# A change to a kernel

A Trainium2 kernel in Tile. Each change is traced through the code before it is run; then its result is given, and at the end why.

## The inputs

From the reference program:

~~~python
D_MODEL = 2048
BATCH = 1
SEQ = 512
DEPTH = 1
EXPAND = 2
D_MIX = EXPAND * D_MODEL
N_GROUPS = 4
GROUP = D_MIX // N_GROUPS
RWKV_HEAD = 64
RWKV_HEADS = GROUP // RWKV_HEAD
RWKV_LORA_W = 64
RWKV_LORA_A = 64
RWKV_GN_EPS = 64e-5
FOX_HEAD = 64
FOX_HEADS = GROUP // FOX_HEAD
GDN_HEAD = 128
GDN_HEADS = GROUP // GDN_HEAD
GDN_CONV = 4
GDN_CHUNK = 64
DIFF_HEAD = 64
DIFF_HEADS = GROUP // (2 * DIFF_HEAD)
Q_BLOCK = 128
NORM_EPS = 1e-6
N_RWKV = 3 * GROUP + RWKV_LORA_W + RWKV_LORA_A
N_FOX = 3 * GROUP + FOX_HEADS
N_GDN = 3 * GROUP + 2 * GDN_HEADS
N_DIFF = 3 * GROUP
N_IN = N_RWKV + N_FOX + N_GDN + N_DIFF + D_MIX
kernel_name = 'hybrid_rwkv7_fox_gdn_diff_block'
_first_inputs = setup_inputs
_narrow_inputs = setup_inputs
~~~

The reference program's inputs, by name, type and shape:

~~~text
x: float32 [1, 512, 2048]
norm_g: float32 [1, 2048]
w_in: float32 [1, 2048, 16544]
w_out: float32 [1, 4096, 2048]
rwkv_mu: float32 [1, 3200]
rwkv_w0: float32 [1, 1024]
rwkv_w_up: float32 [1, 64, 1024]
rwkv_a0: float32 [1, 1024]
rwkv_a_up: float32 [1, 64, 1024]
rwkv_k_k: float32 [1, 1024]
rwkv_k_a: float32 [1, 1024]
rwkv_r_k: float32 [1, 16, 64]
rwkv_ln_g: float32 [1, 1024]
rwkv_ln_b: float32 [1, 1024]
fox_q_g: float32 [1, 64]
fox_k_g: float32 [1, 64]
fox_f_b: float32 [1, 16]
gdn_conv: float32 [1, 4, 3072]
gdn_a_log: float32 [1, 8]
gdn_dt_bias: float32 [1, 8]
gdn_norm_g: float32 [1, 128]
diff_q_g: float32 [1, 64]
diff_k_g: float32 [1, 64]
diff_lq1: float32 [1, 64]
diff_lk1: float32 [1, 64]
diff_lq2: float32 [1, 64]
diff_lk2: float32 [1, 64]
diff_subln_g: float32 [1, 128]
~~~

## The kernel

This version passes the check below. Parts that the changes do not touch are left out, as marked.

~~~python
import heapq
import math
from contextlib import ExitStack
import concourse.bass as bass
import concourse.tile as tile
from concourse import mybir
from concourse._compat import with_exitstack
from concourse.masks import make_identity
F32 = mybir.dt.float32
F32R = mybir.dt.float32r
BF16 = mybir.dt.bfloat16
I32 = mybir.dt.int32
AF = mybir.ActivationFunctionType
ALU = mybir.AluOpType
AX = mybir.AxisListType
PSUM = bass.MemoryType.PSUM
DRAM = bass.MemoryType.DRAM
P = 128
T = 512
NT = T // P
D = 2048
KT = D // P
G = 1024
NJ = G // P
C = 64
NCH = T // C
MT = 4 * NJ
# ... lines 28 to 33 left out
BIG = 1.0e30
SLACK = 1.2
PRIO_CHAIN = 0
PRIO_W = 1_000_000
PRIO_EVAC = 2_000_000
PRIO_MIX = 4_000_000
PRIO_FILL = 6_000_000
PRIO_GEMM = 8_000_000
@with_exitstack
def hybrid_kernel(ctx: ExitStack, tc: tile.TileContext, ins, out, steps=tuple(range(NJ)), ydbg=None, tail=True):
    nc = tc.nc
    TT = nc.vector.tensor_tensor
    TS = nc.vector.tensor_scalar
    STT = nc.vector.scalar_tensor_tensor
    ACT = nc.scalar.activation
    pe = [0.0]
    def MM(o, a, b, **kw):
        n, m = math.prod(b.shape[1:]), math.prod(a.shape[1:])
        if a.dtype == F32:
            pe[0] += 4 * max(n, m, 32) / 2400
        else:
            pe[0] += max(n, 256 if a.dtype == F32R else 128) / 2400
        return nc.tensor.matmul(o, a, b, **kw)
    def transpose(o, a):
        pe[0] += 0.108
        return nc.tensor.transpose(o, a, ident)
    prio = {}
    def band(base):
        for b, (lo, hi) in list(prio.items()):
            if band.cur == b:
                prio[b] = (lo, tc.cur_priority)
        band.cur = base
        tc.cur_priority = prio.setdefault(base, (base, base))[1]
# ... lines 67 to 70 left out
    cp = ctx.enter_context(tc.tile_pool(name="cp", bufs=1))
    wp = ctx.enter_context(tc.tile_pool(name="wp", bufs=1))
    dr = ctx.enter_context(tc.tile_pool(name="dr", bufs=1, space=DRAM))
    pa = ctx.enter_context(tc.tile_pool(name="pa", bufs=1, space=PSUM))
# ... lines 75 to 77 left out
    def bank(tag, name, hold):
        n = len(banks[tag])
        held[name] = tag, taken[tag] % n
        banks[tag][taken[tag] % n] = pe[0] + SLACK * hold
        taken[tag] += 1
        return pa.tile([P, T], F32, name=name, tag=tag, bufs=n)
    def release(name, wait):
        tag, i = held[name]
        banks[tag][i] = pe[0] + SLACK * wait
    def free(tag, n=1):
        while True:
            b = banks[tag]
            t = max(b[(taken[tag] + i) % len(b)] for i in range(n))
            if t <= pe[0]:
                return
            yield min(t - pe[0], 1.0)
# ... lines 94 to 97 left out
    def until(*what):
        while what not in done:
            yield 0.5
    def pacc(name):
        return bank("acc", name, 0.0)
    def psc(name, hold=2.0):
        return bank("sc", name, hold)
    def ptr(name, hold=2.0):
        return bank("tr", name, hold)
    def ppo(name, hold=2.0):
        return bank("po", name, hold)
    hp_cm = tc.tile_pool(name="hp", bufs=1, side="right")
    hp = hp_cm.__enter__()
    xp_cm = tc.tile_pool(name="xp", bufs=1)
    mp = xp_cm.__enter__()
    band(PRIO_W)
    ident = cp.tile([P, P], F32, name="ident")
    make_identity(nc, ident)
    identb = cp.tile([P, P], BF16, name="identb")
    nc.vector.tensor_copy(identb, ident)
    def rsqrt_in(src, y, q, h):
        TS(y.bitcast(I32), src.bitcast(I32), 1, None, op0=ALU.logical_shift_right)
        TS(y.bitcast(I32), y.bitcast(I32), -1.0, float(0x5F3759DF), op0=ALU.mult, op1=ALU.add)
        TS(h, src, -0.5, None, op0=ALU.mult)
        for _ in range(3):
            TT(q, y, y, op=ALU.mult)
            TT(q, q, h, op=ALU.mult)
            STT(y, q, 1.5, y, op0=ALU.add, op1=ALU.mult)
    def rsqrt(pool, src, n, user, j):
        y, q, h = [pool.tile([P, n], F32, name=f"{v}_{user}{j}", tag=f"{v}_{user}", bufs=1)
                   for v in ("rsy", "rsq", "rsh")]
        rsqrt_in(src, y, q, h)
        return y
    w_in_v = w_in.rearrange("(k p) n -> p k n", p=P)
    def load_tm(wr, part, ca, cb):
        wv = wr.rearrange("p (k n) -> p k n", n=256)
        ks = slice(part * 4, part * 4 + 4)
        nc.sync.dma_start(wv[:, :, 0:P], w_in_v[:, ks, ca:ca + P])
        nc.sync.dma_start(wv[:, :, P:256], w_in_v[:, ks, cb:cb + P])
    def mm_tm(accs, t, part, wh, wl, ks=range(4)):
        o = accs[t // 2][:, (t % 2) * 256:(t % 2) * 256 + 256]
        ts_ = slice(t * P, (t + 1) * P)
        for k4 in ks:
            k = part * 4 + k4
            sl = slice(k4 * 256, (k4 + 1) * 256)
            MM(o, hh[:, k, ts_], wh[:, sl], start=(k == 0 and t % 2 == 0), stop=False)
            MM(o, hl[:, k, ts_], wh[:, sl], start=False, stop=False)
            MM(o, hh[:, k, ts_], wl[:, sl], start=False, stop=(k == KT - 1 and t % 2 == 1))
    hh = hp.tile([P, KT, T], F32R, name="hh")
    hl = hp.tile([P, KT, T], F32R, name="hl")
    xs = [mp.tile([P, D], F32, name=f"x{t}") for t in range(NT)]
    gB = mp.tile([P, D], F32, name="gB")
    w0 = []
    def load_x(t):
        nc.sync.dma_start(xs[t], x[t * P:(t + 1) * P, :])
    load_x(0)
    nc.scalar.dma_start(gB, ins["norm_g"].to_broadcast([P, D]))
    load_x(1)
    for part in range(4):
        wr = wp.tile([P, 1024], F32, name=f"w0r{part}", tag="wr", bufs=2) if part < 2 else \
            mp.tile([P, 1024], F32, name=f"w0r{part}")
        load_tm(wr, part, FOX0 + 2 * G, DIFF0 + 2 * G)
        w0.append((wr, mp.tile([P, 1024], F32R, name=f"w0h{part}"), mp.tile([P, 1024], F32R, name=f"w0l{part}")))
# ... lines 161 to 163 left out
    ssx = mp.tile([P, NT], F32, name="ssx")
    for t in range(NT):
        band(PRIO_W)
        sq = mp.tile([P, D], F32, name=f"xsq{t}", tag="xsq", bufs=1)
        ACT(sq, xs[t], AF.Square, accum_out=ssx[:, t:t + 1])
        st = mp.tile([P, 4], F32, name=f"xst{t}", tag="xst", bufs=1)
        TS(st[:, 0:1], ssx[:, t:t + 1], 1.0 / D, 1e-6, op0=ALU.mult, op1=ALU.add)
        rsqrt_in(*[st[:, i:i + 1] for i in range(4)])
        for q in range(4):
            fs = slice(q * T, (q + 1) * T)
            STT(xs[t][:, fs], xs[t][:, fs], st[:, 1:2], gB[:, fs], op0=ALU.mult, op1=ALU.mult)
            ph = bank(("sc", "cr", "sc", "cg")[q], f"ph{t}_{q}", 0.0)
            for i in range(4):
# ... lines 177 to 180 left out
            nc.scalar.copy(dst, phv)
            TT(hl[:, 4 * q:4 * q + 4, t * P:(t + 1) * P], phv, dst.bitcast(F32), op=ALU.subtract)
        for part in range(4):
            wr, wh, wl = w0[part]
            if t == 0:
                band(PRIO_W)
                nc.scalar.copy(wh, wr)
                nc.gpsimd.tensor_tensor(wl, wr, wh.bitcast(F32), op=ALU.subtract)
            band(PRIO_GEMM)
            mm_tm(accs0, t, part, wh, wl)
    band(PRIO_W)
    ones = cp.tile([P, P], F32, name="ones")
    nc.gpsimd.memset(ones, 1.0)
    tri = cp.tile([P, P], F32, name="tri")
    nc.gpsimd.affine_select(out=tri, in_=ones, pattern=[[1, P]], compare_op=ALU.is_ge,
                            fill=0.0, base=0, channel_multiplier=-1)
    sgt = cp.tile([P, P], F32, name="sgt")
    nc.gpsimd.affine_select(out=sgt, in_=ones, pattern=[[-1, P]], compare_op=ALU.is_gt,
                            fill=0.0, base=0, channel_multiplier=1)
    zb = mp.tile([P, P], BF16, name="zb")
    nc.gpsimd.memset(zb, 0.0)
    negm_q = cp.tile([P, P], BF16, name="negm_q")
    nc.gpsimd.affine_select(out=negm_q, in_=zb, pattern=[[-1, P]], compare_op=ALU.is_ge,
                            fill=-BIG, base=0, channel_multiplier=1)
    negm_t = cp.tile([P, P], BF16, name="negm_t")
    nc.gpsimd.affine_select(out=negm_t, in_=zb, pattern=[[1, P]], compare_op=ALU.is_ge,
                            fill=-BIG, base=0, channel_multiplier=-1)
    mask2 = cp.tile([P, P], F32, name="mask2")
# ... lines 209 to 214 left out
    bones = cp.tile([P, P], F32, name="bones")
# ... lines 216 to 218 left out
    scanm = cp.tile([P, T], BF16, name="scanm")
    nc.gpsimd.memset(scanm, 1.0)
    nc.gpsimd.memset(scanm.rearrange("p (c t) -> p c t", t=C)[:, :, 0:1], 0.0)
    al = cp.tile([P, T], F32, name="al")
    disti = mp.tile([P, T], I32, name="disti")
# ... lines 224 to 228 left out
    mp_cm = tc.tile_pool(name="mp", bufs=1)
    mp = mp_cm.__enter__()
    lcp_cm = tc.tile_pool(name="lcp", bufs=1, side="right")
    lcp = lcp_cm.__enter__()
    wcount = [0]
    WN = 1024
    def wsplit(wr, n=WN):
        wh = wp.tile([P, WN], F32R, name=f"wh{wcount[0]}", tag="wh", bufs=3)
        wcount[0] += 1
        wl = wp.tile([P, WN], F32R, name=f"wl{wcount[0]}", tag="wl", bufs=3)
        nc.scalar.copy(wh[:, 0:n], wr[:, 0:n])
        TT(wl[:, 0:n], wr[:, 0:n], wh[:, 0:n].bitcast(F32), op=ALU.subtract)
        return wh, wl
    def wtile():
        return wp.tile([P, WN], F32, name=f"wr{wcount[0]}", tag="wr", bufs=2)
# ... lines 244 to 280 left out
            if part == 3:
                yield need
                band(PRIO_EVAC)
                evac(b, accs[b])
    ydr = [dr.tile([P, T], F32, name=f"ydr{m}") for m in range(MT)]
    def put_y(m, y):
        nc.sync.dma_start(ydr[m], y)
        if ydbg is not None:
            nc.sync.dma_start(ydbg[m], y)
    def mix(acc, i, dst):
        ACT(dst, acc, AF.Copy, scale=omu[:, i:i + 1])
        STT(dst[:, 1:T], acc[:, 0:T - 1], vec("rwkv_mu", i), dst[:, 1:T], op0=ALU.mult, op1=ALU.add)
    stage = wtile()
    rows1, rows2 = stage[:, 0:P], stage[:, P:2 * P]
    lq = stage[:, 2 * P:4 * P].rearrange("p (i f) -> p i f", f=C)
    lprod = stage[:, 4 * P:5 * P].rearrange("p (i f) -> p i f", f=C)
    nc.vector.memset(stage[:, 0:2 * P], 1.0)
    at = {}
    r = 0
    for name, n in (("rwkv_mu", 25), ("rwkv_w0", 8), ("rwkv_a0", 8), ("rwkv_k_k", 8), ("rwkv_k_a", 8),
                    ("rwkv_r_k", 8), ("rwkv_ln_g", 8), ("rwkv_ln_b", 8),
                    ("diff_subln_g", 1), ("gdn_norm_g", 1)):
        src = ins[name][0]
        if name == "rwkv_r_k":
            src = src.rearrange("h d -> (h d)")
        nc.sync.dma_start(rows1[r:r + n, :], src.rearrange("(n p) -> n p", p=P))
        at[name] = r
        r += n
    nc.sync.dma_start(rows2[0:96, :], ins["gdn_conv"][0].rearrange("k (n p) -> (k n) p", p=P))
    gains = ("fox_q_g", "fox_k_g", "diff_q_g", "diff_k_g")
    for i, name in enumerate(gains):
        nc.sync.dma_start(rows2[96 + i:97 + i, :].rearrange("p (h f) -> p h f", f=C),
                          ins[name][0:1, :].unsqueeze(1).to_broadcast([1, 2, C]))
    vec1 = cp.tile([P, P], F32, name="vec1")
    vec2 = cp.tile([P, P], F32, name="vec2")
    omu = cp.tile([P, 25], F32, name="omu")
    w0h = cp.tile([P, 16], F32, name="w0h")
    ka2 = cp.tile([P, 16], F32, name="ka2")
    gain = cp.tile([P, 4], F32, name="gain")
    sub8 = cp.tile([P, 1], F32, name="sub8")
    ls = cp.tile([P, 2], F32, name="ls")
    nlam = cp.tile([P, 1], F32, name="nlam")
    lo = cp.tile([P, T], F32, name="lo")
    fold = cp.tile([C, 32], F32, name="fold")
    beta = cp.tile([P, NT, 8], F32, name="beta")
    gg = cp.tile([P, NT * 8], F32, name="gg")
    gcs = cp.tile([P, NT * 8], F32, name="gcs")
    cdr = dr.tile([16, T], F32, name="cdr")
    gcd = dr.tile([NT, 8, P], F32, name="gcd")
    eg = cp.tile([P, 3, NT, 8], F32, name="eg")
    eg_neg = cp.tile([P, NT, 8], F32, name="eg_neg")
    alog = cp.tile([P, 8], F32, name="alog")
    nc.sync.dma_start(alog, ins["gdn_a_log"].to_broadcast([P, 8]))
    fbias = cp.tile([P, 24], F32, name="fbias")
    nc.sync.dma_start(fbias[:, 0:16], ins["fox_f_b"].to_broadcast([P, 16]))
    nc.sync.dma_start(fbias[:, 16:24], ins["gdn_dt_bias"].to_broadcast([P, 8]))
    for i, name in enumerate(("diff_lq1", "diff_lk1", "diff_lq2", "diff_lk2")):
        nc.sync.dma_start(lq[:, i, :], ins[name].to_broadcast([P, C]))
    def vec(name, i=0):
        return vec1[:, at[name] + i:at[name] + i + 1]
    def convw(tap, n):
        return vec2[:, tap * 24 + n:tap * 24 + n + 1]
    def constants():
        pv = ptr("pv")
        transpose(pv[:, 0:P], rows1)
        transpose(pv[:, P:2 * P], rows2)
        nc.vector.tensor_copy(vec1, pv[:, 0:P])
        nc.vector.tensor_copy(vec2, pv[:, P:2 * P])
        TS(omu, vec1[:, at["rwkv_mu"]:at["rwkv_mu"] + 25], -1.0, 1.0, op0=ALU.mult, op1=ALU.add)
        TS(w0h, vec1[:, at["rwkv_w0"]:at["rwkv_w0"] + 16], 0.5, None, op0=ALU.mult)
        TS(ka2[:, 0:8], vec1[:, at["rwkv_k_a"]:at["rwkv_k_a"] + 8], 0.5, None, op0=ALU.mult)
        TS(ka2[:, 8:16], ka2[:, 0:8], -1.0, 1.0, op0=ALU.mult, op1=ALU.add)
        nc.vector.tensor_copy(gain, vec2[:, 96:100])
        for i in (0, 2):
            TS(gain[:, i:i + 1], gain[:, i:i + 1], C ** -0.5, None, op0=ALU.mult)
        TS(sub8, vec("diff_subln_g"), 0.8, None, op0=ALU.mult)
        TT(lprod, lq[:, 0::2, :], lq[:, 1::2, :], op=ALU.mult)
        nc.vector.tensor_reduce(ls, lprod, axis=AX.X, op=ALU.add)
        ACT(ls, ls, AF.Exp)
        TT(nlam, ls[:, 1:2], ls[:, 0:1], op=ALU.subtract)
        TS(nlam, nlam, -(0.8 - 0.6 * math.exp(0.0)), None, op0=ALU.add)
    def gates_gemm():
        band(PRIO_W)
        wr = wtile()
        wv = wr[:, 0:512].rearrange("p (k n) -> p k n", n=32)
        nc.sync.dma_start(wv[:, :, 0:16], w_in_v[:, :, FOX0 + 3 * G:FOX0 + 3 * G + 16])
        nc.sync.dma_start(wv[:, :, 16:32], w_in_v[:, :, GDN0 + 3 * G:GDN0 + 3 * G + 16])
        whl = wp.tile([P, WN], F32R, name="whl", tag="wh", bufs=3)
        whv = whl.rearrange("p (k s n) -> p k s n", s=2, n=32)
        nc.scalar.copy(whv[:, :, 0, :], wv)
        TT(whv[:, :, 1, :], wv, whv[:, :, 0, :].bitcast(F32), op=ALU.subtract)
        band(PRIO_GEMM)
        acc_g = pacc("acc_gates")
        for k in range(KT):
            band(PRIO_GEMM)
            sl = slice(k * C, (k + 1) * C)
            MM(acc_g[0:C, :], whl[:, sl], hh[:, k, :], start=(k == 0), stop=False)
            MM(acc_g[0:C, :], whl[:, sl], hl[:, k, :], start=False, stop=(k == KT - 1))
            yield
        return acc_g
    def gates(fab0):
        pf = ptr("pf")
        for t in range(NT):
            MM(pf[:, t * 32:(t + 1) * 32], fab0[:, t * P:(t + 1) * P], fold, start=True, stop=True)
        fab = mp.tile([P, NT, 32], F32, name="fab", tag="at", bufs=4)
        pfv = pf[:, 0:128].rearrange("p (t n) -> p t n", n=32)
        TT(fab[:, :, 0:24], pfv[:, :, 0:24], fbias.unsqueeze(1).to_broadcast([P, NT, 24]), op=ALU.add)
        ACT(beta, pfv[:, :, 24:32], AF.Tanh, scale=0.5)
        TS(beta, beta, 0.5, 0.5, op0=ALU.mult, op1=ALU.add)
        fa = fab[:, :, 0:24]
        e1 = mp.tile([P, NT, 24], F32, name="e1", tag="at", bufs=4)
        STT(e1, fa, -1.0, fa, op0=ALU.mult, op1=ALU.min)
        ACT(e1, e1, AF.Exp)
        e2 = mp.tile([P, NT, 24], F32, name="e2", tag="at", bufs=4)
        TS(e2, e1, 2.0, None, op0=ALU.add)
        nc.vector.reciprocal(e2, e2)
        TT(e1, e1, e2, op=ALU.mult)
        s2 = mp.tile([P, NT, 24], F32, name="s2", tag="tmp", bufs=2)
        TT(s2, e1, e1, op=ALU.mult)
        TS(e2, s2, 1.0 / 17, None, op0=ALU.mult)
        for kk in range(7, 0, -1):
            STT(e2, e2, 1.0 / (2 * kk + 1), s2, op0=ALU.add, op1=ALU.mult)
        STT(e2, e2, 1.0, e1, op0=ALU.add, op1=ALU.mult)
        lf = mp.tile([P, NT, 24], F32, name="lf", tag="at", bufs=4)
        TS(lf[:, :, 0:16], fa[:, :, 0:16], 0.0, None, op0=ALU.min)
        STT(lf[:, :, 0:16], e2[:, :, 0:16], -2.0, lf[:, :, 0:16], op0=ALU.mult, op1=ALU.add)
        TS(lf[:, :, 16:24], fa[:, :, 16:24], 0.0, None, op0=ALU.max)
        STT(lf[:, :, 16:24], e2[:, :, 16:24], 2.0, lf[:, :, 16:24], op0=ALU.mult, op1=ALU.add)
        ACT(alog, alog, AF.Exp)
        STT(lf[:, :, 16:24], lf[:, :, 16:24], -1.0, alog.unsqueeze(1).to_broadcast([P, NT, 8]),
            op0=ALU.mult, op1=ALU.mult)
        lf_c = mp.tile([P, NT, 16], F32, name="lf_c", tag="at", bufs=4)
        nc.vector.tensor_copy(lf_c, lf[:, :, 0:16])
        nc.vector.tensor_copy(gg.rearrange("p (t h) -> p t h", h=8), lf[:, :, 16:24])
        yield 7.0
        yield from free("tr")
        pcs = ptr("pcs", 1.0e9)
        for t in range(NT):
            o = pcs[:, t * 16:(t + 1) * 16]
            for s in range(t):
                MM(o, ones, lf_c[:, s, :], start=(s == 0), stop=False)
            MM(o, tri, lf_c[:, t, :], start=(t == 0), stop=True)
        for i, m in enumerate((tri, sgt, ones)):
            MM(pcs[:, 64 + 32 * i:96 + 32 * i], m, gg, start=True, stop=True)
        nc.vector.tensor_copy(gcs, pcs[:, 64:96])
        cf = mp.tile([P, NT, 16], F32, name="cf", tag="at", bufs=4)
        nc.vector.tensor_copy(cf, pcs[:, 0:64].rearrange("p (t h) -> p t h", h=16))
        yield 1.2
        yield from free("sc")
        pct = psc("pct")
        for t in range(NT):
            MM(pct[0:16, t * P:(t + 1) * P], cf[:, t, :], ident, start=True, stop=True)
        MM(pct[32:64, 0:P], gcs, ident, start=True, stop=True)
        gct = mp.tile([C, P], F32, name="gct", tag="at", bufs=4)
        nc.vector.tensor_copy(gct[32:64], pct[32:64, 0:P])
        nc.gpsimd.dma_start(gcd.rearrange("t h s -> (t h) s"), gct[32:64])
        ncf = mp.tile([16, T], F32, name="ncf", tag="at", bufs=4)
        ACT(ncf, pct[0:16, :], AF.Copy, scale=-1.0)
        nc.scalar.dma_start(cdr, ncf)
        ACT(eg, pcs[:, 64:160].rearrange("p (i t h) -> p i t h", i=3, h=8), AF.Exp)
        TS(eg_neg, eg[:, 0], -1.0, None, op0=ALU.mult)
        release("pcs", 2.0)
        done.add(("gates",)); print("AT",round(pe[0]),("gates",))
    c1 = 0.5 * math.exp(-0.5)
    def rwkv_evac(j, i, acc):
        s = "rkv"[i]
        if s == "v":
            t = mp.tile([P, T], F32, name=f"rw_{s}{j}", tag="bon", bufs=2)
        else:
            t = lcp.tile([P, T], F32, name=f"rw_{s}{j}", tag="lc", bufs=8)
        mix(acc, 8 * i + j, t)
        return t
    def rwkv_local(j, res, st):
        rm, km, vm = res["r"], res["k"], res["v"]
        js = slice(j * P, (j + 1) * P)
        lw_up = res["up"]
        yield from until("solved", j - 1)
        yield from free("sc", 2)
        pw = psc(f"pw{j}", 2.5)
        MM(pw, lw_up[0:C, :], lo[0:C, :], start=True, stop=True)
        pw2 = psc(f"pa{j}", 2.5)
        MM(pw2, lw_up[C:P, :], lo[C:P, :], start=True, stop=True)
        lw = lcp.tile([P, T], F32, name=f"lw{j}", tag="lc", bufs=8)
        ACT(lw, pw, AF.Tanh, scale=0.5, bias=w0h[:, j:j + 1])
        ta = lcp.tile([P, T], F32, name=f"ta{j}", tag="lc", bufs=8)
        ACT(ta, pw2, AF.Tanh, scale=0.5, bias=w0h[:, 8 + j:9 + j])
        TS(lw, lw, -c1, -c1, op0=ALU.mult, op1=ALU.add)
        yield 1.2
# ... lines 469 to 472 left out
        E1 = lcp.tile([P, NCH, C + 1], F32, name=f"E1_{j}", tag="lc", bufs=8)
        nc.gpsimd.memset(E1[:, :, 0:1], 1.0)
        ACT(E1[:, :, 1:C + 1], lwv, AF.Exp)
        Wc = mp.tile([P, NCH], F32, name=f"Wc{j}", tag="Wc", bufs=2)
        nc.gpsimd.tensor_copy(Wc, E1[:, :, C])
        E2 = lcp.tile([P, T], F32, name=f"E2_{j}", tag="lc", bufs=8)
        ACT(E2, lw, AF.Exp, scale=-1.0)
        yield 1.2
        kk = lcp.tile([P, T], F32, name=f"kk{j}", tag="lc", bufs=8)
        ACT(kk, km, AF.Copy, scale=vec("rwkv_k_k", j))
        cv = lambda t: t.rearrange("p (c t) -> p c t", t=C)
        BK = mp.tile([P, NCH, 2, C], F32, name=f"BK{j}", tag="BK", bufs=1)
        t1 = lcp.tile([P, T], F32, name=f"t1_{j}", tag="lc", bufs=8)
        STT(t1, ta, 1.0, E2, op0=ALU.add, op1=ALU.mult)
        STT(BK[:, :, 0, :], cv(t1), -0.5, cv(kk), op0=ALU.mult, op1=ALU.mult)
        TS(ta, ta, ka2[:, j:j + 1], ka2[:, 8 + j:9 + j], op0=ALU.mult, op1=ALU.add)
        TT(ta, ta, km, op=ALU.mult)
        ACT(km, km, AF.Square, scale=vec("rwkv_k_k", j))
        TT(BK[:, :, 1, :], cv(ta), cv(E2), op=ALU.mult)
        STT(ta, rm, vec("rwkv_r_k", j), ta, op0=ALU.mult, op1=ALU.mult)
        yield 5.0
        yield from free("tr")
# ... lines 495 to 497 left out
        nr = mp.tile([P, NT, 2], F32, name=f"nr{j}", tag="nr", bufs=1)
        TS(nr, pn[:, 0:8].rearrange("p (t h) -> p t h", h=2), 1e-6, None, op0=ALU.add)
        nc.vector.reciprocal(nr, nr)
        NV = mp.tile([P, NCH, 2], F32, name=f"NV{j}", tag="NV", bufs=2)
# ... lines 502 to 506 left out
        blk = dr.tile([NB, 32, 32], F32, name=f"blk{j}", tag="blk", bufs=2)
        st.update(AR=AR, ET=ET, BKt=BKt, ZV=ZV, W=Wc, bon=vm, blk=blk)
        for q in range(2):
            yield from until("rwkv_half", j - 1, q)
            qs = slice(4 * q, 4 * q + 4)
            A_ = mp.tile([P, 4, 2, C], F32, name=f"AR{j}_{q}", tag=f"AR{q}", bufs=1)
# ... lines 513 to 516 left out
            E_ = mp.tile([P, 4, 2, P], F32, name=f"ET{j}_{q}", tag=f"ET{q}", bufs=1)
# ... lines 518 to 523 left out
            for i in range(4):
                for h in range(2):
                    STT(E_[:, i, h, :], pse[h][:, i * P:(i + 1) * P], NV[:, 4 * q + i, h:h + 1], mask2,
                        op0=ALU.mult, op1=ALU.mult)
            for h in range(2):
                rs = slice(32 * h, 32 * h + 32)
                b0 = 16 * h + 8 * q
                nc.gpsimd.dma_start(blk[b0:b0 + 8].rearrange("c s t -> s c t"),
                                    E_[rs, :, :, rs].rearrange("p c h t -> p (c h) t"))
            AR.append(A_)
            ET.append(E_)
# ... lines 535 to 537 left out
            B_ = mp.tile([P, 4, 2, C], F32, name=f"BKt{j}_{q}", tag=f"BKt{q}", bufs=1)
# ... lines 539 to 542 left out
            TT(B_.rearrange("p c h t -> p (c h) t"), pt.rearrange("p (g t) -> p g t", t=C),
               NV[:, qs].rearrange("p c h -> p (c h)").unsqueeze(2).to_broadcast([P, 8, C]), op=ALU.mult)
            BKt.append(B_)
            if q:
# ... lines 547 to 552 left out
        for q in range(2):
            Z_ = mp.tile([P, 4, P], F32, name=f"ZV{j}_{q}", tag=f"ZV{q}", bufs=1)
# ... lines 555 to 560 left out
        MM(pb, bones, ta, start=True, stop=True)
        TT(vm, pb, vm, op=ALU.mult)
        done.add(("rwkv_local", j)); print("AT",round(pe[0]),("rwkv_local", j))
    def rwkv_chain(j, st, XT):
        yt = mp.tile([P, NT, P], F32, name=f"yt{j}", tag="yt", bufs=1)
        Sb = mp.tile([P, P], F32, name=f"Sb{j}", tag="Sb", bufs=1)
        nc.gpsimd.memset(Sb, 0.0)
        Wc = st["W"]
        for c in range(NCH):
            AR, ET, BKt, ZV = (st[n][c // 4][:, c % 4] for n in ("AR", "ET", "BKt", "ZV"))
            X = XT[c // 4][:, 2 * (c % 4):2 * (c % 4) + 2]
# ... lines 572 to 579 left out
            rs = mp.tile([C, P], F32, name=f"rs{j}_{c}", tag="rs", bufs=1)
            band(PRIO_CHAIN)
            nc.vector.tensor_copy(rs, ps[0:C, 0:P])
            band(PRIO_MIX)
            for h in range(2):
                hs = slice(h * C, (h + 1) * C)
                MM(ps[0:C, P + h * C:P + (h + 1) * C], X[:, h, :], rs[:, hs], start=True, stop=True)
            yield 1.4
            band(PRIO_CHAIN)
# ... lines 589 to 593 left out
            if c < NCH - 1:
                MM(ps[:, 2 * P:3 * P], BKt.rearrange("p h t -> p (h t)"), ZV, start=True, stop=True)
                band(PRIO_CHAIN)
                W = Wc[:, c:c + 1]
                tS = mp.tile([P, C], F32, name=f"tS{j}_{c}", tag="tS", bufs=1)
# ... lines 599 to 602 left out
                for h in range(2):
                    hs = slice(h * C, (h + 1) * C)
                    o = ps[hs, 2 * P + h * C:2 * P + (h + 1) * C]
                    if c:
                        STT(Sb[hs, hs], o, W[hs, :], tS[hs, :], op0=ALU.mult, op1=ALU.add)
                    else:
                        TS(Sb[hs, hs], o, W[hs, :], None, op0=ALU.mult)
# ... lines 610 to 615 left out
        mu = mp.tile([P, 8], F32, name=f"gm{j}", tag="gm", bufs=1)
        nc.vector.tensor_reduce(mu, yg, axis=AX.X, op=ALU.add)
        TS(mu, mu, 1.0 / C, None, op0=ALU.mult)
        TT(yg, yg, mu.unsqueeze(2).to_broadcast([P, 8, C]), op=ALU.subtract)
        sq = mp.tile([P, T], F32, name=f"ysq{j}", tag="tmp", bufs=2)
        ACT(sq, yt.rearrange("p t f -> p (t f)"), AF.Square)
# ... lines 622 to 624 left out
        rs_ = rsqrt(mp, mu, 8, "gn", j)
        TT(yg, yg, rs_.unsqueeze(2).to_broadcast([P, 8, C]), op=ALU.mult)
        yield 8.0
        yield from free("tr")
        pt = ptr(f"pY{j}")
        for t in range(NT):
            transpose(pt[:, t * P:(t + 1) * P], yt[:, t, :])
        y = mp.tile([P, T], F32, name=f"yr{j}", tag="tmp", bufs=2)
        ACT(y, pt, AF.Identity, scale=vec("rwkv_ln_g", j), bias=vec("rwkv_ln_b", j))
        TT(y, y, st["bon"], op=ALU.add)
        put_y(j, y)
        done.add(("bonus", j)); print("AT",round(pe[0]),("bonus", j))
    def gdn_evac(j, i, acc):
        s = "qkv"[i]
        n = 8 * i + j
        if s == "v":
            a = mp.tile([P, T], F32, name=f"gc_{s}{j}", tag="gc_v", bufs=1)
        else:
            a = mp.tile([P, T], F32, name=f"gc_{s}{j}", tag=f"gc_{s}", bufs=1)
        ACT(a, acc, AF.Copy, scale=convw(3, n))
        for d in (1, 2, 3):
            STT(a[:, d:T], acc[:, 0:T - d], convw(3 - d, n), a[:, d:T], op0=ALU.mult, op1=ALU.add)
        return a
    def gdn_silu(j, s, a):
        t = mp.tile([P, T], F32, name=f"gt_{s}{j}", tag="tmp", bufs=2)
        ACT(t, a, AF.Tanh, scale=0.5)
        STT(a, t, 1.0, a, op0=ALU.add, op1=ALU.mult)
    def gdn_sums(j, s, pt):
        sq = mp.tile([P, T], F32, name=f"gsq{s}{j}", tag="tmp", bufs=2)
        ss = mp.tile([P, NT], F32, name=f"gss{s}{j}", tag="gss", bufs=2)
        ACT(sq, pt, AF.Square)
        nc.vector.tensor_reduce(ss, sq.rearrange("p (t f) -> p t f", f=P), axis=AX.X, op=ALU.add)
        TS(ss, ss, 4e-6, None, op0=ALU.add)
        return ss
    def gdn_transposed(j, s, a):
        pt = ptr(f"pg{s}{j}", 3.0)
        for t in range(NT):
            transpose(pt[:, t * P:(t + 1) * P], a[:, t * P:(t + 1) * P])
        return pt
    def gdn_local(j, res):
        yield from until("gdn_chain", j - 1)
        GA = mp.tile([P, NT, 2, P], F32, name=f"GA{j}", tag="GA", bufs=1)
        Dm = GA[:, :, 1, :]
        nc.gpsimd.dma_start(Dm, gcd[:, j, :].unsqueeze(0).to_broadcast([P, NT, P]))
        gdn_silu(j, "v", res["v"])
        yield 2.5
        for c in range(NT):
            STT(Dm[:, c], Dm[:, c], gcs[:, c * 8 + j:c * 8 + j + 1], negm_t, op0=ALU.subtract, op1=ALU.add)
        ACT(Dm, Dm, AF.Exp)
        yield from until("gk", j)
        k2 = res["k"]
        gdn_silu(j, "k", k2)
        yield 7.0
        yield from free("tr")
        pt = gdn_transposed(j, "k", k2)
        KTs = mp.tile([P, NT, P], F32, name=f"KTs{j}", tag="KTs", bufs=1)
        nc.scalar.copy(KTs.rearrange("p t f -> p (t f)"), pt)
        ssk = gdn_sums(j, "k", pt)
        rk = rsqrt(mp, ssk, 4, "gk", j)
        sc = mp.tile([P, 4, NT], F32, name=f"gsc{j}", tag="gsc", bufs=2)
        nb, ks, vn_s, cq = sc[:, 0, :], sc[:, 1, :], sc[:, 2, :], sc[:, 3, :]
        TT(nb, rk, rk, op=ALU.mult)
        TT(nb, nb, beta[:, :, j], op=ALU.mult)
        TT(ks, nb, eg[:, 1, :, j], op=ALU.mult)
        TS(nb, nb, -1.0, None, op0=ALU.mult)
        STT(vn_s, ssk, 0.5, rk, op0=ALU.mult, op1=ALU.mult)
        TT(KTs, KTs, ks.unsqueeze(2).to_broadcast([P, NT, P]), op=ALU.mult)
        yield 5.0
        yield from until("gdn_out", j - 1)
        yield from free("tr")
        pt = gdn_transposed(j, "v", res["v"])
        vn = mp.tile([P, NT, P], F32, name=f"vn{j}", tag="vn", bufs=1)
        TT(vn, pt.rearrange("p (t f) -> p t f", f=P), vn_s.unsqueeze(2).to_broadcast([P, NT, P]), op=ALU.mult)
        yield from until("gq", j)
        q2 = res["q"]
        gdn_silu(j, "q", q2)
        yield 8.0
        for q in range(2):
            yield from free("sc")
            ps = psc(f"pK{j}_{q}", 2.5)
            for c in (2 * q, 2 * q + 1):
                cs = slice(c * P, (c + 1) * P)
                o = ps[:, (c % 2) * 256:(c % 2) * 256 + 256]
                MM(o[:, 0:P], k2[:, cs], k2[:, cs], start=True, stop=True)
                MM(o[:, P:2 * P], k2[:, cs], q2[:, cs], start=True, stop=True)
            for c in (2 * q, 2 * q + 1):
                o = ps[:, (c % 2) * 256:(c % 2) * 256 + 256]
                STT(GA[:, c], o.rearrange("p (i f) -> p i f", f=P), nb[:, c:c + 1],
                    GA[:, c, 1, :].unsqueeze(1).to_broadcast([P, 2, P]), op0=ALU.mult, op1=ALU.mult)
        return dict(q2=q2, k2=k2, KTs=KTs, vn=vn, GA=GA, cq=cq)
    def gdn_norms(j, q2, cq):
        yield from free("tr")
        rq = rsqrt(mp, gdn_sums(j, "q", gdn_transposed(j, "q", q2)), 4, "gq", j)
        TS(cq, rq, P ** -0.5, None, op0=ALU.mult)
    def gdn_chain(j, st, XG):
        q2, k2, KTs, vn, GA, cq = (st[n] for n in ("q2", "k2", "KTs", "vn", "GA", "cq"))
        ot = vn
        S = mp.tile([P, P], F32, name=f"Sg{j}", tag="Sg", bufs=1)
        for c in range(NT):
# ... lines 724 to 726 left out
            if c:
                MM(ps[:, 0:P], k2[:, cs], S, start=True, stop=True)
                MM(ps[:, P:2 * P], q2[:, cs], S, start=True, stop=True)
                rs = mp.tile([P, P], F32, name=f"grs{j}_{c}", tag="gs", bufs=4)
                band(PRIO_CHAIN)
                STT(rs, ps[:, 0:P], eg_neg[:, c, j:j + 1], vn[:, c, :], op0=ALU.mult, op1=ALU.add)
                band(PRIO_MIX)
            else:
                rs = vn[:, 0, :]
            yield 2.4
            MM(ps[:, 2 * P:3 * P], XG[:, c, :], rs, start=True, stop=True)
            Y = mp.tile([P, P], F32, name=f"gY{j}_{c}", tag="gs", bufs=4)
            band(PRIO_CHAIN)
# ... lines 740 to 745 left out
            if c < NT - 1:
                band(PRIO_CHAIN)
                if c:
                    STT(S, S, eg[:, 2, c, j:j + 1], ps[:, 0:P], op0=ALU.mult, op1=ALU.add)
                else:
                    nc.vector.tensor_copy(S, ps[:, 0:P])
                band(PRIO_MIX)
            if c:
                ACT(ot[:, c, :], ps[:, P:2 * P], AF.Copy, scale=eg[:, 0, c, j:j + 1])
                TT(ot[:, c, :], ot[:, c, :], ps[:, 3 * P:4 * P], op=ALU.subtract)
            else:
                TS(ot[:, c, :], ps[:, 3 * P:4 * P], -1.0, None, op0=ALU.mult)
            release(f"pG{j}_{c}", 3.0)
        done.add(("gdn_chain", j)); print("AT",round(pe[0]),("gdn_chain", j))
        sq = mp.tile([P, T], F32, name=f"osq{j}", tag="tmp", bufs=2)
        ACT(sq, ot.rearrange("p t f -> p (t f)"), AF.Square)
        so = mp.tile([P, NT], F32, name=f"gso{j}", tag="gso", bufs=2)
        nc.vector.tensor_reduce(so, sq.rearrange("p (t f) -> p t f", f=P), axis=AX.X, op=ALU.add)
        TT(so, so, cq, op=ALU.mult)
        TT(so, so, cq, op=ALU.mult)
# ... lines 766 to 769 left out
        TT(rr, rr, cq, op=ALU.mult)
        TT(ot, ot, rr.unsqueeze(2).to_broadcast([P, NT, P]), op=ALU.mult)
        yield 5.0
        yield from free("tr")
# ... lines 774 to 776 left out
        y = mp.tile([P, T], F32, name=f"yg{j}", tag="tmp", bufs=2)
# ... lines 778 to 780 left out
    NB = 48
    def inverses(j, ET, GA, blk, start_rwkv):
        for q in range(4):
            rs = slice(32 * q, 32 * q + 32)
            nc.gpsimd.dma_start(blk[32 + 4 * q:36 + 4 * q].rearrange("c s t -> s c t"), GA[rs, :, 0, rs])
        yield from until("BK", j)
        A = mp.tile([112, 32, 32], F32, name=f"bA{j}", tag="BK", bufs=1)
# ... lines 788 to 792 left out
        X = lcp.tile([112, 16, 32], F32, name=f"bX{j}", tag="lc", bufs=8)
# ... lines 794 to 797 left out
        pr = lcp.tile([112, 512], F32, name=f"bP{j}", tag="lc", bufs=8)
        for t in range(1, 32):
            band(PRIO_FILL)
            n, w = (t + 1) // 2, t + 1
            pv_ = pr[:, 0:n * w].rearrange("p (a b) -> p a b", b=w)
            TT(pv_, X[:, 0:n, 0:w], A[:, 0:w, t].unsqueeze(1).to_broadcast([112, n, w]), op=ALU.mult)
            nc.vector.tensor_reduce(X[:, 0:n, t], pv_, axis=AX.X, op=ALU.add)
            if t % 4 == 0:
                yield 2.4 + 0.06 * t
        xb = dr.tile([NB, 16, 2, 32], F32, name=f"xb{j}", tag="xb", bufs=2)
# ... lines 808 to 812 left out
        XT = [t[0:C, :, 0:C] for t in ETf]
        for q in range(2):
            for h in range(2):
                rs = slice(32 * h, 32 * h + 32)
                b0 = 16 * h + 8 * q
                nc.gpsimd.dma_start(XT[q][rs, :, rs], xb[b0:b0 + 8].rearrange("c s t -> s c t"))
        XG = GA[:, :, 0, :]
        for q in range(4):
            rs = slice(32 * q, 32 * q + 32)
            nc.gpsimd.dma_start(XG[rs, :, rs], xb[32 + 4 * q:36 + 4 * q].rearrange("c s t -> s c t"))
        yield 14.5
        yield from until("rwkv_local", j)
        XN = lcp.tile([P, 16, 32], F32, name=f"XN{j}", tag="lc", bufs=8)
        for q in range(2):
            nc.vector.transpose(XN[0:32, 8 * q:8 * q + 8], XT[q][0:32, :, 0:32])
        XNg = mp.tile([P, 4, 32], F32, name=f"XNg{j}", tag="gs", bufs=4)
        for b in range(2):
            rs = slice(64 * b, 64 * b + 32)
            nc.vector.transpose(XNg[rs], XG[rs, :, rs])
        yield 2.0
        yield from free("sc")
# ... lines 834 to 836 left out
        Gs = lcp.tile([P, 16, 32], F32, name=f"Gs{j}", tag="lc", bufs=8)
# ... lines 838 to 854 left out
        Gg = mp.tile([P, NT, 32], F32, name=f"Gg{j}", tag="gs", bufs=4)
# ... lines 856 to 859 left out
        XL = lcp.tile([C, NT, C], F32, name=f"XL{j}", tag="lc", bufs=8)
# ... lines 861 to 880 left out
        G2 = lcp.tile([P, NT, C], F32, name=f"G2{j}", tag="lc", bufs=8)
# ... lines 882 to 887 left out
    def qk_evac(j, kind):
        tiles = []
        def evac(b, acc):
            if b == 0:
                tiles.extend(mp.tile([P, NT, P], F32, name=f"{s}a{kind}{j}", tag="qa", bufs=2) for s in "qk")
                tiles.append(mp.tile([P, 16], F32, name=f"ss{kind}{j}", tag="ss", bufs=2))
            qa, ka, ss = tiles
            av = acc.rearrange("p (t s f) -> p t s f", t=2, s=2)
            sq = mp.tile([P, T], F32, name=f"sq{kind}{j}_{b}", tag="tmp", bufs=2)
            ACT(sq, acc, AF.Square)
            for s, dst in enumerate((qa, ka)):
                nc.scalar.copy(dst[:, 2 * b:2 * b + 2, :], av[:, :, s])
            nc.vector.tensor_reduce(ss[:, 8 * b:8 * b + 8], sq.rearrange("p (g f) -> p g f", f=C),
                                    axis=AX.X, op=ALU.add)
        return tiles, evac
    def qk_heads(j, ev, kind):
        qa, ka, ss = ev
        gi = 0 if kind == "fox" else 2
        TS(ss, ss, 1.0 / C, 1e-6, op0=ALU.mult, op1=ALU.add)
        rs = rsqrt(mp, ss, 16, "qk", f"{kind}{j}")
        yield 3.0
        rv = rs.rearrange("p (t s h) -> p t s h", t=NT, s=2)
        for s, dst in enumerate((qa, ka)):
            dv = dst.rearrange("p t (h f) -> p t h f", f=C)
            TT(dv, dv, rv[:, :, s].unsqueeze(3).to_broadcast([P, NT, 2, C]), op=ALU.mult)
        yield 1.2
        QS = mp.tile([P, 2, T], F32R, name=f"QS{kind}{j}", tag="QS", bufs=1)
        KD = mp.tile([P, 2, T], F32R, name=f"KD{kind}{j}", tag="KD", bufs=1)
        KL = mp.tile([P, T], F32R, name=f"KL{kind}{j}", tag="KL", bufs=1)
        halves = slice(0, C), slice(C, P)
        for s, src in enumerate((qa, ka)):
# ... lines 919 to 922 left out
            for h in range(2):
# ... lines 924 to 927 left out
                if s:
                    ACT(KD[other, h], pt[hs], AF.Copy, scale=g)
                STT(KL[hs] if s else QS[other, h], pt[hs], g, big.bitcast(F32), op0=ALU.mult, op1=ALU.subtract)
            yield 2.0
        yield 4.0
        done.add((kind + "_qk", j)); print("AT",round(pe[0]),(kind + "_qk", j))
        return QS, KD, KL
    def scores(qk, qi, name, biases, masked):
        QS, KD, KL = qk
# ... lines 937 to 945 left out
        for h in range(2):
# ... lines 947 to 949 left out
            mx = mp.tile([P, 1], F32, name=f"mx{name}_{h}", tag="mx", bufs=4)
            pr = mp.tile([P, T], F32, name=f"pr{name}_{h}", tag="at", bufs=4)
            sm = mp.tile([P, 1], F32, name=f"sm{name}_{h}", tag="sm", bufs=4)
# ... lines 953 to 957 left out
    def transposed(pr, qi, name):
        yield from free("tr")
        pt = ptr(f"pP{name}")
        for kt in range(qi + 1):
            transpose(pt[:, kt * P:(kt + 1) * P], pr[:, kt * P:(kt + 1) * P])
        kv = (qi + 1) * P
        nc.scalar.copy(pr[:, 0:kv], pt[:, 0:kv])
        yield 1.8
    def blocks(scored, weighted):
        cur = yield from scored(0)
        yield 3.5
        for qi in range(NT):
            nxt = (yield from scored(qi + 1)) if qi < NT - 1 else None
            yield 2.0 if nxt else 3.5
            yield from weighted(qi, cur)
            cur = nxt
    def fox(j, ev, values, nb):
# ... lines 975 to 977 left out
        V = values[0][:, :, 0:P]
        yield from free("po")
        po = ppo(f"po{j}", 1.0e9)
        def scored(qi):
            kv = (qi + 1) * P
            res = yield from scores(qk, qi, f"f{j}_{qi}", [nb[:, h, 0:kv] for h in range(2)], False)
            for pr, sm in res:
                nc.vector.reciprocal(sm, sm)
                TS(pr[:, 0:kv], pr[:, 0:kv], sm, None, op0=ALU.mult)
            return res
        def weighted(qi, res):
            for h, (pr, _) in enumerate(res):
                yield from transposed(pr, qi, f"f{j}_{qi}_{h}")
                for kt in range(qi + 1):
                    MM(po[h * C:(h + 1) * C, qi * P:(qi + 1) * P], V[:, kt, h * C:(h + 1) * C],
                       pr[:, kt * P:(kt + 1) * P], start=(kt == 0), stop=(kt == qi))
        yield from blocks(scored, weighted)
        y = mp.tile([P, T], F32, name=f"yf{j}", tag="at", bufs=4)
# ... lines 996 to 999 left out
    def diff(j, ev, V):
# ... lines 1001 to 1005 left out
        s0 = mp.tile([P, NT], F32, name=f"s0_{j}", tag="s0", bufs=2)
        def scored(qi):
            kv = (qi + 1) * P
            (p0, sm0), (p1, sm1) = yield from scores(qk, qi, f"d{j}_{qi}", [al[:, T - kv:T]] * 2, True)
            nc.vector.reciprocal(sm1, sm1)
            nc.vector.reciprocal(s0[:, qi:qi + 1], sm0)
            STT(sm1, sm1, nlam, sm0, op0=ALU.mult, op1=ALU.mult)
            STT(p0[:, 0:kv], p1[:, 0:kv], sm1, p0[:, 0:kv], op0=ALU.mult, op1=ALU.add)
            return p0
        def weighted(qi, p0):
            yield from transposed(p0, qi, f"d{j}_{qi}")
            for kt in range(qi + 1):
                MM(po[:, qi * P:(qi + 1) * P], p0[:, kt * P:(kt + 1) * P], V[:, kt, :],
                   start=(kt == 0), stop=(kt == qi))
        yield from blocks(scored, weighted)
        done.add(("values", j)); print("AT",round(pe[0]),("values", j))
        sq = mp.tile([P, T], F32, name=f"dsq{j}", tag="at", bufs=4)
        ACT(sq, po, AF.Square)
        od = mp.tile([P, NT, P], F32, name=f"od{j}", tag="at", bufs=4)
        nc.scalar.copy(od.rearrange("p t f -> p (t f)"), po)
        release(f"pd{j}", 2.5)
        so = mp.tile([P, NT], F32, name=f"dso{j}", tag="dso", bufs=2)
        nc.vector.tensor_reduce(so, sq.rearrange("p (t f) -> p t f", f=P), axis=AX.X, op=ALU.add)
        TT(so, so, s0, op=ALU.mult)
        TT(so, so, s0, op=ALU.mult)
# ... lines 1031 to 1033 left out
        TT(rr, rr, s0, op=ALU.mult)
        TT(od, od, rr.unsqueeze(2).to_broadcast([P, NT, P]), op=ALU.mult)
        yield 8.0
        yield from free("tr")
# ... lines 1038 to 1040 left out
        y = mp.tile([P, T], F32, name=f"yd{j}", tag="at", bufs=4)
# ... lines 1042 to 1046 left out
    def spawn(wait, gen):
        count[0] += 1
        heapq.heappush(threads, (pe[0] + SLACK * wait, count[0], gen))
    def gdn(j, res, local):
        yield from until("gates")
        gst = yield from gdn_local(j, res)
        done.add(("gdn_local", j)); print("AT",round(pe[0]),("gdn_local", j))
        spawn(4.0, gdn_norms(j, gst["q2"], gst["cq"]))
        yield 1.5
        yield from until("ET", j)
        XG = yield from inverses(j, local["ET"], gst["GA"], local["blk"],
                                 lambda XT: spawn(1.5, rwkv_chain(j, local, XT)))
        done.add(("inverses", j)); print("AT",round(pe[0]),("inverses", j))
        spawn(1.0, gdn_chain(j, gst, XG))
    def v_evac(V):
        def evac(b, acc):
            nc.scalar.copy(V[:, 2 * b:2 * b + 2, :].rearrange("p t f -> p (t f)"), acc)
        return evac
    first = [g * NJ + j for j in range(NJ // 2) for g in range(4)]
    gdr = {m: dr.tile([P, T], F32, name=f"gdr{m}") for m in first}
    early = first[:2] if tail else []
    second = [g * NJ + j for j in range(NJ // 2, NJ) for g in range(4)]
    def silu2(th, acc):
        ACT(th, acc, AF.Tanh, scale=0.5)
        STT(th, th, 1.0, acc, op0=ALU.add, op1=ALU.mult)
    def gated(pool, m, acc, tags, bufs):
        band(PRIO_EVAC)
        yv = pool.tile([P, T], F32, name=f"zy{m}", tag=tags[0], bufs=bufs)
        nc.scalar.dma_start(yv, ydr[m])
        th = pool.tile([P, T], F32, name=f"zt{m}", tag=tags[1], bufs=bufs)
        silu2(th, acc)
        STT(yv, th, 0.5, yv, op0=ALU.mult, op1=ALU.mult)
        return yv
    def new_v(j):
        return mp.tile([P, NT, 256], F32, name=f"V{j}", tag="V", bufs=1)
    def main():
        acc = yield from gemm_fm(LORA0, "lora")
        band(PRIO_EVAC)
        constants()
        mix(acc, 24, lo)
        ACT(lo[0:C, :], lo[0:C, :], AF.Tanh)
        acc = yield from gates_gemm()
        band(PRIO_EVAC)
        TT(fold, ident[0:C, 0:32], ident[0:C, 32:64], op=ALU.add)
        fab0 = mp.tile([C, T], F32, name="fab0", tag="tmp", bufs=2)
        nc.vector.tensor_copy(fab0, acc[0:C, :])
        spawn(1.0, gates(fab0))
        for j in steps:
            rres, gres = {}, {}
            band(PRIO_MIX)
            rres["up"] = mp.tile([P, P], F32, name=f"lw_up{j}", tag="lwu", bufs=1)
            js = slice(j * P, (j + 1) * P)
            nc.scalar.dma_start(rres["up"][0:C, :], ins["rwkv_w_up"][0][:, js])
            nc.scalar.dma_start(rres["up"][C:P, :], ins["rwkv_a_up"][0][:, js])
            for i, s_ in enumerate("rkv"):
                acc = yield from gemm_fm(R0 + i * G + j * P, f"{s_}{j}")
                yield ("rwkv_local", "rwkv_local", "bonus")[i], j - 1 - i // 2
                band(PRIO_EVAC)
                rres[s_] = rwkv_evac(j, i, acc)
            local = {}
            spawn(2.0, rwkv_local(j, rres, local))
            for i in (2, 1, 0):
                s_ = "qkv"[i]
                acc = yield from gemm_fm(GDN0 + i * G + j * P, f"g{s_}{j}")
                yield "gdn_chain" if i < 2 else "gdn_local", j - 1
                band(PRIO_EVAC)
                gres[s_] = gdn_evac(j, i, acc)
                done.add(("g" + s_, j)); print("AT",round(pe[0]),("g" + s_, j))
                if i == 2:
                    spawn(2.5, gdn(j, gres, local))
            yield "fox", j - 1
            band(PRIO_MIX)
            nb = mp.tile([P, 2, T], F32, name=f"nb{j}", tag="nb", bufs=1)
            nc.sync.dma_start(nb, cdr[2 * j:2 * j + 2].unsqueeze(0).to_broadcast([P, 2, T]))
            fev, evac = qk_evac(j, "fox")
            yield from gemm_tm(FOX0 + j * P, FOX0 + G + j * P, f"fqk{j}", evac, ("diff_qk", j - 1), True)
            values = []
            spawn(2.0, fox(j, fev, values, nb))
            if j == 0:
                V = V0
                for m in early:
                    acc = yield from gemm_fm(Z0 + m * P, f"z{m}")
                    band(PRIO_EVAC)
                    g = mp.tile([P, T], F32, name=f"zt{m}", tag="tmp", bufs=2)
                    silu2(g, acc)
                    nc.scalar.dma_start(gdr[m], g)
            else:
                V = new_v(j)
# ... lines 1135 to 1153 left out
    with tc.manual_schedule(engines={nc.tensor.engine}):
        ST=None
# ... lines 1156 to 1179 left out
    zp_cm = tc.tile_pool(name="zp", bufs=1, side="right")
    zp = zp_cm.__enter__()
    op_a = ctx.enter_context(tc.tile_pool(name="op_a", bufs=1))
    gh, gl = {}, {}
    def run(gen):
        while True:
            try:
                next(gen)
            except StopIteration as e:
                return e.value
    for m in second:
        acc = run(gemm_fm(Z0 + m * P, f"z{m}"))
        g = gated(zp, m, acc, ("zy", "zt"), 3)
        gh[m] = op_a.tile([P, T], F32R, name=f"gh{m}")
        gl[m] = op_a.tile([P, T], F32R, name=f"gl{m}")
        nc.scalar.copy(gh[m], g)
        TT(gl[m], g, gh[m].bitcast(F32), op=ALU.subtract)
    zp_cm.__exit__(None, None, None)
    hp_cm.__exit__(None, None, None)
    op_b = ctx.enter_context(tc.tile_pool(name="op_b", bufs=1, side="right"))
    band(PRIO_MIX)
    for m in first:
        gh[m] = op_b.tile([P, T], F32R, name=f"gh{m}")
        gl[m] = op_b.tile([P, T], F32R, name=f"gl{m}")
        gr = op_b.tile([P, T], F32, name=f"gr{m}", tag="gr", bufs=4)
        nc.gpsimd.dma_start(gr, gdr[m])
        if m in early:
            yv = op_b.tile([P, T], F32, name=f"yv{m}", tag="gr", bufs=4)
            nc.gpsimd.dma_start(yv, ydr[m])
            STT(gr, gr, 0.5, yv, op0=ALU.mult, op1=ALU.mult)
        nc.scalar.copy(gh[m], gr)
        TT(gl[m], gr, gh[m].bitcast(F32), op=ALU.subtract)
    w_out_v = w_out.rearrange("(g j p) n -> p g j n", p=P, g=4)
    x_v = x.rearrange("(t p) n -> p t n", p=P)
# ... lines 1214 to 1216 left out
    for nb in range(D // T):
# ... lines 1218 to 1237 left out
        for t in range(NT):
            band(PRIO_EVAC)
            xo = op_a.tile([P, T], F32, name=f"xo{nb}_{t}", tag="xo", bufs=6)
# ... lines 1241 to 1243 left out
_INS = ['x', 'norm_g', 'w_in', 'w_out', 'rwkv_mu', 'rwkv_w0', 'rwkv_w_up', 'rwkv_a0', 'rwkv_a_up', 'rwkv_k_k',
# ... lines 1245 to 1247 left out
def kernel(**inputs):
# ... lines 1249 to 1255 left out
    for name in _INS:
        a = _np.ascontiguousarray(inputs[name])
        arrays[f"in_{name}"] = a
        aps[name] = nc.dram_tensor(f"in_{name}", a.shape, _mybir.dt.from_np(a.dtype), kind="ExternalInput").ap()
    o = nc.dram_tensor("out_0", inputs["x"].shape, F32, kind="ExternalOutput").ap()
# ... lines 1261 to 1265 left out
~~~

## The check

Each version is built for the chip and then run in the instruction-level simulator with its race detector on. The run must end, and the outputs must be finite and agree with the reference within bounds. A version can fail by a data race, a semaphore race, a deadlock, NaN or inf, wrong values, a read of memory that it has not written, or a refusal by the build. The simulator fills memory that was never written with NaN and refuses most reads of bytes that still belong to an earlier tile. Tile gives a tile its slot at its first write; tiles of one tag take their slots in the order in which the code first writes them, while other ready work may be reordered; a deadlock over slots is found when the kernel is built.

## Change 1, to the kernel above

~~~diff
--- before.py
+++ after.py
@@ -321,10 +321,10 @@
     ls = cp.tile([P, 2], F32, name="ls")
     nlam = cp.tile([P, 1], F32, name="nlam")
     lo = cp.tile([P, T], F32, name="lo")
-    fold = cp.tile([C, 32], F32, name="fold")
     beta = cp.tile([P, NT, 8], F32, name="beta")
     gg = cp.tile([P, NT * 8], F32, name="gg")
     gcs = cp.tile([P, NT * 8], F32, name="gcs")
+    gcx = cp.tile([P, 4, NT * 8], F32, name="gcx")
     cdr = dr.tile([16, T], F32, name="cdr")
     gcd = dr.tile([NT, 8, P], F32, name="gcd")
     eg = cp.tile([P, 3, NT, 8], F32, name="eg")
@@ -379,6 +379,8 @@
             yield
         return acc_g
     def gates(fab0):
+        fold = mp.tile([C, 32], F32, name="fold", tag="at", bufs=4)
+        TT(fold, ident[0:C, 0:32], ident[0:C, 32:64], op=ALU.add)
         pf = ptr("pf")
         for t in range(NT):
             MM(pf[:, t * 32:(t + 1) * 32], fab0[:, t * P:(t + 1) * P], fold, start=True, stop=True)
@@ -422,7 +424,16 @@
             MM(o, tri, lf_c[:, t, :], start=(t == 0), stop=True)
         for i, m in enumerate((tri, sgt, ones)):
             MM(pcs[:, 64 + 32 * i:96 + 32 * i], m, gg, start=True, stop=True)
-        nc.vector.tensor_copy(gcs, pcs[:, 64:96])
+        for b in range(4):
+            rs = slice(32 * b, 32 * b + 32)
+            MM(pcs[rs, 160:192], tri[rs, rs], gg[rs], start=True, stop=True)
+        nc.vector.tensor_copy(gcs, pcs[:, 160:192])
+        nc.vector.tensor_copy(gcx, gcs.unsqueeze(1).to_broadcast([P, 4, NT * 8]))
+        for b in range(1, 4):
+            ks = slice(0, 32 * b)
+            o = pcs[ks, 192 + 32 * b:224 + 32 * b]
+            MM(o, sgt[ks, ks], gg[ks], start=True, stop=True)
+            TS(gcx[ks, b, :], o, -1.0, None, op0=ALU.mult)
         cf = mp.tile([P, NT, 16], F32, name="cf", tag="at", bufs=4)
         nc.vector.tensor_copy(cf, pcs[:, 0:64].rearrange("p (t h) -> p t h", h=16))
         yield 1.2
@@ -669,7 +680,10 @@
         gdn_silu(j, "v", res["v"])
         yield 2.5
         for c in range(NT):
-            STT(Dm[:, c], Dm[:, c], gcs[:, c * 8 + j:c * 8 + j + 1], negm_t, op0=ALU.subtract, op1=ALU.add)
+            for b in range(4):
+                bs = slice(32 * b, 32 * b + 32)
+                STT(Dm[:, c, bs], Dm[:, c, bs], gcx[:, b, c * 8 + j:c * 8 + j + 1], negm_t[:, bs],
+                    op0=ALU.subtract, op1=ALU.add)
         ACT(Dm, Dm, AF.Exp)
         yield from until("gk", j)
         k2 = res["k"]
@@ -1087,7 +1101,6 @@
         ACT(lo[0:C, :], lo[0:C, :], AF.Tanh)
         acc = yield from gates_gemm()
         band(PRIO_EVAC)
-        TT(fold, ident[0:C, 0:32], ident[0:C, 32:64], op=ALU.add)
         fab0 = mp.tile([C, T], F32, name="fab0", tag="tmp", bufs=2)
         nc.vector.tensor_copy(fab0, acc[0:C, :])
         spawn(1.0, gates(fab0))
~~~

### Trace

1. Hunks in order.
 - Constants: `fold` leaves pool `cp`; `gcx` [P, 4, 32] F32 enters it.
 - `gates` head: `fold` becomes an `mp` tile of tag "at" (bufs=4), written there by `TT`.
 - `gates` sums: four K=32 matmuls into `pcs[rs, 160:192]`; `gcs` copies those columns; `gcx` is filled by a broadcast copy; three matmuls go into `pcs[ks, 192 + 32 * b:...]`, each followed by a `TS` into `gcx[ks, b, :]`.
 - `gdn_local`: one STT per c becomes four of 32 columns, with `gcx` as scalar.
 - `main`: the old `TT(fold, ...)` goes.

2. Does `fold` have a writer before its first read? `TT(fold, ident[0:C, 0:32], ident[0:C, 32:64])` precedes the `pf` matmuls in the same generator, and `ident` is written early by `make_identity`. Both SBUF inputs start at partition 0. The removed line fed only that tile, and no printed line reads `fold` outside `gates`. `mp` is looked up at run time, after its rebinding to the later pool, so the tile is not in the early pool.

3. Can one more "at" tile stall the rotation? Order now: fold, fab, e1, e2, lf, lf_c, cf, gct, ncf. Counting four slots cyclically, lf would take fold's, whose last readers are the four `pf` matmuls; fab depends on those through `pfv`, so they finish without lf. lf_c would take fab's; fab's last reads are the `TS` lines building lf, earlier. cf would take e1's, last read in the final e2 `STT`. gct would take e2's, last read by the lf STTs. ncf would take lf's, last read by the `gg` copy. Every holder ends before its successor's first write, so no cycle arises inside `gates`. Across its yields only lf_c, then cf, stays needed. The size of `fold`, 128 bytes a partition, is below the 2048 of `pr`, which shares the tag.

4. Space: `gcx` is 4·32·4 = 512 bytes a partition and `fold` gives back 128 in `cp`; growth is 384 bytes. The total cannot be formed from the printed lines.

5. PSUM columns. Existing: 0:64 for `pcs` cumulative sums, 64:160 for the three products. New: 160:192, then b=1 at 224:256, b=2 at 256:288, b=3 at 288:320. All lie inside 512 columns and none overlap. Each new matmul has start and stop set and is alone in its group. A start clears written bits of its bank and quadrants, not data; the earlier groups are all closed by then, so no partial sum is lost. `eg` later reads 64:160, still intact.

6. Operand partitions. b=0: `tri[0:32, 0:32]`, `gg[0:32]`, output 0:32. b=2: rows 64:96, output 64:96. b=3: rows 96:128, output 96:128. Stationary and moving operands start on the same partition. The Trainium skill's TensorE page allows row and column positions 0/32/64/96 matching the operand starts, so (96, 96) is legal. In the second loop K = M = 32, 64, 96, all from partition 0.

7. Do four row tiles into one bank collide? Nothing waits between these matmuls, and their row groups differ, so they can run together. The Trainium skill's PSUM page quotes a warning that different row tiles cannot access one bank at the same time, and gives the measured collision for different row tiles as one bank × 32-partition quadrant. Here block b writes only partitions 32b to 32b+31: the row tile changes, but so does the column tile, and no two share a quadrant. The same page permits different column tiles on disjoint partitions of a bank, and finds different quadrants clean for pairs of engines. By the partition-level rule there is no conflict; the broader wording, by bank alone, leaves a residual risk. The preceding K=128 matmuls occupy all row groups, so they are not such a pair of small tiles.

8. Vector reads against later matmuls: `tensor_copy(gcs, pcs[:, 160:192])` reads the bank, then b=1 writes 224:256 in it, and `TS` reads that before b=2 writes. Different engines on one bank within one tensor are serialized by Tile. The chain goes PE, DVE, PE, DVE, each waiting only on something earlier, so it is no deadlock. `pcs` is held at 1.0e9 until `release`.

9. Bytes of `gcx`: the broadcast copy writes all [128, 4, 32] from `gcs`, whose four quadrants all come from step 6. The `TS` lines then overwrite rows 0:32 at b=1, 0:64 at b=2, 0:96 at b=3. Vector-on-vector writes are ordered by Tile's tracking. `gdn` passes `until("gates")` before reading, and the data waits are tracked.

10. Values. `tri[p, f]` is 1 for f ≥ p, so the block product is an inclusive sum inside 32 rows: `gcs` is now local. `gcd` comes from `gcs` through `gct`, hence also local. `sgt[p, f]` is 1 for p > f, so the product at row s sums u with s < u < 32b, negated into `gcx`. Check s=10, t=70: b=2, Dm = sum(64..70) + sum(11..63) = sum(11..70), the wanted g[t]−g[s]. Same block s=66, t=70: sum(64..70) − sum(64..66) = sum(67..70). First block, b=0: plain difference. Last, s=95, b=3: sum over an empty range is 0, leaving the local sum at t, right. For s=100, t=70 the copied finite `gcs` meets −1e30 from `negm_t`, and the exponential gives 0.

11. Are other users of `gcs` left with the global sum? Printed readers are the `gct` transpose and the old STT, both accounted for. `eg` and `eg_neg` come straight from `pcs`. Parts of gdn_chain are left out; no printed line there uses `gcs`.

12. The new STT: `Dm[:, c, bs]`, `negm_t[:, bs]`, scalar `gcx[:, b, c * 8 + j:...]` [P, 1]; index at most 31, columns at most 128. All start at partition 0, in SBUF, in the dtypes used before. The loop name `b` shadows nothing used later in that function.

13. Weighing: the algebra closes, and slots, columns and order close. The riskiest access is the set of four diagonal row tiles in one PSUM bank, closed by `rs` choosing a separate quadrant for each output; a stricter per-bank check would turn it into a conflict. The forecast is that the version passes.

Verdict before the run: it passes the check (chance of passing: 69 in 100).

### Result

The version passed the check.

## Why change 1 passed

A near version read memory that it had not written, or went out of bounds:

~~~text
RuntimeError: Attempt to read data for sbuf tensor gcx_610 (id: 61) accessed memory that's partially uninitialized
~~~

From that version to this one:

~~~diff
--- before.py
+++ after.py
@@ -429,12 +429,10 @@
             MM(pcs[rs, 160:192], tri[rs, rs], gg[rs], start=True, stop=True)
         nc.vector.tensor_copy(gcs, pcs[:, 160:192])
-        for b in range(4):
-            rs = slice(32 * b, 32 * b + 32)
-            nc.vector.tensor_copy(gcx[rs, b, :], gcs[rs])
-            if b:
-                ks = slice(0, 32 * b)
-                o = pcs[ks, 192 + 32 * b:224 + 32 * b]
-                MM(o, sgt[ks, ks], gg[ks], start=True, stop=True)
-                TS(gcx[ks, b, :], o, -1.0, None, op0=ALU.mult)
+        nc.vector.tensor_copy(gcx, gcs.unsqueeze(1).to_broadcast([P, 4, NT * 8]))
+        for b in range(1, 4):
+            ks = slice(0, 32 * b)
+            o = pcs[ks, 192 + 32 * b:224 + 32 * b]
+            MM(o, sgt[ks, ks], gg[ks], start=True, stop=True)
+            TS(gcx[ks, b, :], o, -1.0, None, op0=ALU.mult)
         cf = mp.tile([P, NT, 16], F32, name="cf", tag="at", bufs=4)
         nc.vector.tensor_copy(cf, pcs[:, 0:64].rearrange("p (t h) -> p t h", h=16))
~~~

The easiest place to break was `gcx`, a new tile read over all its rows. In `gdn_local` each STT takes `gcx[:, b, c * 8 + j:c * 8 + j + 1]` as scalar over all 128 partitions, though only rows with s ≤ t matter; `negm_t` gives the others −1e30.

The near version wrote block b only through `gcx[rs, b, :]` and `gcx[ks, b, :]`. That left rows 32:128 of block 0, 64:128 of block 1 and 96:128 of block 2 unwritten; block 3 was full. The message names `gcx` as partially uninitialized. The reader is likely that STT, the only printed one. An added mask does not excuse the operand being read first.

Here `nc.vector.tensor_copy(gcx, gcs.unsqueeze(1).to_broadcast([P, 4, NT * 8]))` writes all [128, 4, 32] first, and the `TS` lines then replace rows 0:32, 0:64 and 0:96 of blocks 1 to 3. The rows that the near version left unwritten now hold finite local sums, so after −1e30 the exponential gives 0. The rule, that memory read must have been written, comes from the check and the message.

The values also hold: for s=10, t=70, local sum(64..70) plus sum(11..63) gives sum(11..70).

The trace in hindsight. The forecast was right. Step 9 decided it: it names the broadcast copy as writing all of `gcx` before the `TS` lines, which is the line the near version lacked, and step 10 adds that the spare rows are finite and masked. Step 13 ranks the diagonal matmuls as riskiest instead, though the near run shows `gcx` coverage was the place that broke. The result settles the space left open in step 4. It does not settle step 7 for the chip: four row tiles write one bank in separate quadrants, and the quoted guide words that limit by bank; not run on hardware. Parts of `gdn_chain` are left out, as step 11 says.

To carry over. When a new scalar tile is filled block by block for the rows that count but read as `[:, ...]`, check that every row of every block is written with a finite value, because a later additive mask does not stop the read.
